# A change to a kernel

A Trainium2 kernel in Tile for eight cores. Each change is traced through the code before it is run; then its result is given, and at the end why.

## The inputs

From the reference program:

~~~python
D_MODEL = 1024
BATCH = 1
SEQ = 1024
DEPTH = 1
CHUNK = 64
D_MIX = D_MODEL
D_ATTN = D_MIX // 2
D_SSM = D_MIX - D_ATTN
HEAD_DIM = 64
N_Q_HEADS = D_ATTN // HEAD_DIM
N_KV_HEADS = 2
GQA_GROUP = N_Q_HEADS // N_KV_HEADS
D_KV = N_KV_HEADS * HEAD_DIM
WINDOW = 128
WINDOW_CHUNKS = WINDOW // CHUNK
SSM_GROUP_CH = 16
N_SSM_GROUPS = D_SSM // SSM_GROUP_CH
SSM_STATE = 64
D_IN_PROJ = D_ATTN + 2 * D_KV + D_SSM
D_FF = 2816
EPS = 1e-6
DT_MIN = 1e-3
DT_MAX = 1e-1
kernel_name = "hymba_swa_sink_s5_macaron"
~~~

The reference program's inputs, by name, type and shape, before any split over the cores:

~~~text
x: bfloat16 [1, 1024, 1024]
ff1_norm: bfloat16 [1, 1024]
ff1_w_gate: bfloat16 [1, 1024, 2816]
ff1_w_up: bfloat16 [1, 1024, 2816]
ff1_w_down: bfloat16 [1, 2816, 1024]
mix_norm: bfloat16 [1, 1024]
w_in: bfloat16 [1, 1024, 1280]
sink: bfloat16 [1, 8]
a_re: bfloat16 [1, 32, 64]
a_im: bfloat16 [1, 32, 64]
b_re: bfloat16 [1, 32, 64, 16]
b_im: bfloat16 [1, 32, 64, 16]
c_re: bfloat16 [1, 32, 16, 64]
c_im: bfloat16 [1, 32, 16, 64]
d_skip: bfloat16 [1, 512]
log_dt: bfloat16 [1, 32]
w_glu: bfloat16 [1, 512, 512]
b_glu: bfloat16 [1, 512]
attn_out_norm: bfloat16 [1, 512]
ssm_out_norm: bfloat16 [1, 512]
w_out: bfloat16 [1, 1024, 1024]
ff2_norm: bfloat16 [1, 1024]
ff2_w_gate: bfloat16 [1, 1024, 2816]
ff2_w_up: bfloat16 [1, 1024, 2816]
ff2_w_down: bfloat16 [1, 2816, 1024]
final_norm: bfloat16 [1024]
~~~

## The kernel

This version passes the check below. Parts that the changes do not touch are left out, as marked.

~~~python
import math
import numpy as np
import concourse.bass as bass
import concourse.tile as tile
from concourse import mybir
from concourse.kernels.custom_comms.operand import DstId, remote_transfer
from concourse.libnrt import (
    PhysicalAddress,
    TRN2_NUM_CORES_PER_NODE,
    get_dma_mask_from_physical,
    logical_to_physical_core_id,
)
F32 = mybir.dt.float32
BF16 = mybir.dt.bfloat16
ALU = mybir.AluOpType
ACT = mybir.ActivationFunctionType
AX = mybir.AxisListType
GROUPS = [list(range(8))]
EPS = 1e-6
D = 1024
KT = 8
NM = 11
DEPTH = 4
MAGIC = 12582912.0
TWO_PI = 6.2831845
NODE = TRN2_NUM_CORES_PER_NODE
SLOT_ALIKE = all(
# ... lines 28 to 30 left out
def exch(tc, cc, dsts, plan, incs, ns=1500):
    recv = cc[0].sems[cc[1]]
    cc[1] += 1
    cc = cc[0]
# ... lines 35 to 83 left out
def kernel(tc, ins, outs):
# ... lines 85 to 89 left out
    V, gp, sp, act = nc.vector, nc.gpsimd, nc.sync, nc.scalar
# ... lines 91 to 97 left out
    tau_np = np.tile(np.concatenate([np.arange(9), np.arange(7, -1, -1), np.arange(128)])[None].astype(np.float32), (128, 1))
# ... lines 99 to 102 left out
    c_flag = nc.inline_tensor(flag_np, name="c_flag")
    with ExitStack() as es:
        wp = es.enter_context(tc.tile_pool(name="wp", bufs=1))
        cp = es.enter_context(tc.tile_pool(name="cp", bufs=1))
        wk = es.enter_context(tc.tile_pool(name="wk", bufs=1))
        sg_pool = es.enter_context(tc.tile_pool(name="sgp", bufs=2))
        PS = bass.MemoryType.PSUM
        pg_ = es.enter_context(tc.tile_pool(name="pg", bufs=2, space=PS))
        pd_ = es.enter_context(tc.tile_pool(name="pd", bufs=2, space=PS))
        pm_ = es.enter_context(tc.tile_pool(name="pm", bufs=4, space=PS))
        def mbank(shape, dt=F32, name="mb"):
            return pm_.tile(shape, dt, tag="m", name=name)
        def dbank():
            return pd_.tile([128, 512], F32, tag="d", name="db")
        def pt2(name, shape, dt=F32):
            return wk.tile(shape, dt, name=name)
        HF = [slice(0, 64), slice(64, 128)]
        OWN, PRT = HF
        mhalf = cp.tile([128, 1], F32, name="mhalf")
        V.memset(mhalf[:], -0.5)
        warm = cp.tile([128, 1], F32, name="warm")
        def gain_bc(nm, src, ld, tag=None):
            t = cp.tile([128, D], BF16, name=nm, tag=tag or nm)
            ld(out=t[:], in_=src.partition_broadcast(128))
            return t
        def gain_half(nm, src, ld):
            t = cp.tile([128, 512], BF16, name=nm)
            for j in range(2):
                ld(out=t[HF[j], :], in_=src[j * 512:(j + 1) * 512].partition_broadcast(64))
            return t
        g1 = gain_bc("g1", ins["ff1_norm"][0], act.dma_start)
        cst = cp.tile([128, 913], BF16, name="cst")
        act.dma_start(out=cst[:], in_=c_cst[:])
        ident = cst[:, 0:128]
        TAU = cst[:, 640:785]
        pid_s = sp.partition_id()
        xin = [cp.tile([128, D], BF16, name="xin%d" % h) for h in range(2)]
        own_t = pid_s * 64
        prt_t = (pid_s // 2) * 128 + ((pid_s + 1) % 2) * 64
        def load_x(h):
            xh = ins["x"][0, 512 * h:512 * (h + 1), :]
            sp.dma_start(out=xin[h][OWN, :], in_=xh[bass.ds(own_t, 64), :])
            sp.dma_start(out=xin[h][PRT, :], in_=xh[bass.ds(prt_t, 64), :])
        xres = [cp.tile([128, 512], BF16, name="xres%d" % h) for h in range(2)]
        def load_xres(h):
            xh = ins["x"][0, 512 * h:512 * (h + 1), :]
            for j in range(2):
                sp.dma_start(out=xres[h][HF[j], :], in_=xh[bass.ds(own_t, 64), j * 512:(j + 1) * 512])
        stg = cp.tile([128, 83], BF16, name="stg")
        cl = cp.tile([32, 2, 128], BF16, name="cl")
        bglr = cp.tile([1, 512], BF16, name="bglr")
        flag = cp.tile([128, 1], F32, name="flag")
        def small_loads_a():
            act.dma_start(out=stg[:, 2:4], in_=ins["a_im"][0].rearrange("(q g) p -> (g p) q", g=2))
            for g in range(2):
                act.dma_start(out=stg[g * 64:(g + 1) * 64, 4:6], in_=ins["log_dt"][0].rearrange("(q g) -> g q", g=2)[g].partition_broadcast(64))
            act.dma_start(out=stg[:, 0:2], in_=ins["a_re"][0].rearrange("(q g) p -> (g p) q", g=2))
        def small_loads_c():
            for h in range(2):
                gp.dma_start(out=stg[h * 64:(h + 1) * 64, 70:71], in_=ins["d_skip"][0].rearrange("(c o) -> c o", o=1))
            gp.dma_start(out=stg[:, 71:75], in_=ins["attn_out_norm"][0].rearrange("(k p) -> p k", p=128))
            gp.dma_start(out=stg[:, 75:79], in_=ins["ssm_out_norm"][0].rearrange("(k p) -> p k", p=128))
            for e in range(2):
                gp.dma_start(out=stg[e * 64:(e + 1) * 64, 79:83], in_=ins["sink"][0].rearrange("(c e) -> e c", e=2)[e].partition_broadcast(64))
            gp.dma_start(out=bglr[:], in_=ins["b_glu"][:])
            pid_g = gp.partition_id()
            gp.dma_start(out=flag[:], in_=c_flag[bass.ds(pid_g, 1), :].partition_broadcast(128).rearrange("p a b -> p (a b)"))
        def small_loads_b():
            for k, nm in enumerate(("b_re", "b_im")):
                gp.dma_start(out=stg[:, 6 + 32 * k:38 + 32 * k].rearrange("p (q h) -> p q h", q=2), in_=ins[nm][0].rearrange("(q g) p h -> (g p) q h", g=2))
            for k, nm in enumerate(("c_re", "c_im")):
                for q in range(2):
                    gp.dma_start(out=cl[q * 16:(q + 1) * 16, k, :].rearrange("h (g p) -> h g p", g=2), in_=ins[nm][0, 2 * q:2 * q + 2].rearrange("g h p -> h g p"))
        flight = []
        def paced(out, in_):
            i = sp.dma_start(out=out, in_=in_)
            if len(flight) >= DEPTH:
                tc.add_manual_dep(
                    i.ins, flight[-DEPTH].ins.name,
                    mybir.DependencyInfo(mybir.DependencyClass.Sync, mybir.DependencyReason.DATA),
                    reason="loads in flight")
            flight.append(i)
        def load_gu(wgd, wud, mid=None):
            gs, us = [], []
            for i in range(6):
                w = 256 if i < 5 else 128
                g = wp.tile([128, KT, w], BF16, tag="ag%d" % i, name="wg%d" % i)
                u = wp.tile([128, KT, w], BF16, tag="au%d" % i, name="wu%d" % i)
                n = 2 if i < 5 else 1
                for t, d in ((g, wgd), (u, wud)):
                    v = d[0, :, i * 256:i * 256 + w].rearrange("(k p) f -> p k f", p=128)
                    for j in range(n):
                        ks = slice(j * KT // n, (j + 1) * KT // n)
                        paced(t[:, ks, :], v[:, ks, :])
                gs.append(g)
                us.append(u)
                if mid and i == 0:
                    mid()
            return gs, us
        def load_d(wdd):
            ds_ = []
            for i in range(6):
                n = 2 if i < 5 else 1
                t = wp.tile([128, n, D], BF16, tag="ad%d" % i, name="wd%d" % i)
                for j in range(n):
                    paced(t[:, j, :], wdd[0, (2 * i + j) * 128:(2 * i + j + 1) * 128, :])
                ds_.append(t)
            return ds_
        small_loads_a()
        load_x(0)
        f1g, f1u = load_gu(ins["ff1_w_gate"], ins["ff1_w_up"], lambda: load_x(1))
        for h in range(2):
            load_xres(h)
        f1d = load_d(ins["ff1_w_down"])
        gmix = gain_half("gmix", ins["mix_norm"][0], paced)
        w_in = wp.tile([128, KT, 1280], BF16, name="w_in")
        w_out = wp.tile([128, KT, D], BF16, name="w_out")
        w_glu = wp.tile([128, 4, 512], BF16, name="w_glu")
        def load_k(t, src, lo, hi, step):
            v = src[0, :, lo:hi].rearrange("(k p) f -> p k f", p=128)
            for k in range(0, t.shape[1], step):
                paced(t[:, k:k + step, lo:hi], v[:, k:k + step, :])
        load_k(w_in, ins["w_in"], 768, 1280, 2)
        load_k(w_in, ins["w_in"], 512, 768, 4)
        load_k(w_in, ins["w_in"], 0, 512, 2)
        load_k(w_glu, ins["w_glu"], 0, 512, 2)
        load_k(w_out, ins["w_out"], 0, D, 1)
        def load_f2():
            g2 = gain_half("g2", ins["ff2_norm"][0], paced)
            f2g, f2u = load_gu(ins["ff2_w_gate"], ins["ff2_w_up"])
            f2d = load_d(ins["ff2_w_down"])
            gf = gain_half("gf", ins["final_norm"][:], paced)
            return g2, f2g, f2u, f2d, gf
        ones = cp.tile([128, 1], BF16, name="ones")
        V.memset(ones[:], 1.0 / 512)
        onesr = cp.tile([1, 64], BF16, name="onesr")
        V.memset(onesr[:], 1.0)
        def rstd_of(ss, rows, eps, name):
            e = wk.tile([128, 1], F32, name=name + "_e")
            r = wk.tile([128, 1], F32, name=name + "_r")
            if len(ss) == 2:
                V.scalar_tensor_tensor(e[rows], ss[0], eps, ss[1], ALU.add, ALU.add)
            else:
                V.tensor_scalar(e[rows], ss[0], eps, None, ALU.add)
            gp.tensor_tensor(r[rows], e[rows], mhalf[rows], ALU.pow)
            return r
        def norm_scale(xt, rows, gbc, h, name, dve=False):
            ss = wk.tile([128, 2], F32, name=name + "_ss")
            xs = wk.tile([128, D], BF16, tag="xs%d" % h, name=name + "_xs")
            for i in range(2):
                sl = slice(i * 512, (i + 1) * 512)
                if dve:
                    V.scalar_tensor_tensor(xs[rows, sl], xt[rows, sl], 1.0 / D, xt[rows, sl], ALU.mult, ALU.mult, accum_out=ss[rows, i:i + 1])
                else:
                    act.activation(xs[rows, sl], xt[rows, sl], ACT.Square, scale=1.0 / 32, accum_out=ss[rows, i:i + 1])
            r = rstd_of([ss[rows, 0:1], ss[rows, 1:2]], rows, EPS, name)
            for i in range(2):
                sl = slice(i * 512, (i + 1) * 512)
                V.scalar_tensor_tensor(xs[rows, sl], xt[rows, sl], r[rows], gbc[rows, sl], ALU.mult, ALU.mult)
            return xs
        pairs = cp.tile([128, 128], F32, name="pairs")
        def norm_sq(xt, h, name):
            ss = wk.tile([128, 1], F32, name=name + "_ss")
            ys = wk.tile([128, 512], BF16, tag="ys%d" % h, name=name + "_ys")
            act.activation(ys[:], xt[:], ACT.Square, scale=1.0 / 32, accum_out=ss[:])
            return ss, ys
        def norm_r(n, name):
            pss = mbank([128, 1])
            nc.tensor.matmul(pss[:], pairs[:], n[0][:], start=True, stop=True)
            return rstd_of([pss[:]], slice(0, 128), EPS, name)
        def norm_y(n, xt, r, gh):
            V.scalar_tensor_tensor(n[1][:], xt[:], r[:], gh[:], ALU.mult, ALU.mult)
            return n[1]
        def norm_own(xt, gh, h, name):
            n = norm_sq(xt, h, name)
            return norm_y(n, xt, norm_r(n, name), gh)
        def transpose_own(ys, dst):
            pt = mbank([128, 4, 128], BF16)
            for a in range(4):
                nc.tensor.transpose(pt[:, a, :], ys[:, a * 128:(a + 1) * 128], ident)
            pv = pt[:].rearrange("p a (b t) -> p a b t", b=2)
            act.copy(dst[:, 0:2], pv[:, 0:2])
            V.tensor_copy(dst[:, 2:4], pv[:, 2:4])
        def transpose_rows(xs, rows, dst):
            n = rows.stop - rows.start
            for i in range(2):
                pt = mbank([128, 4, n], BF16)
                for k in range(4):
                    kt = i * 4 + k
                    nc.tensor.transpose(pt[:, k, :], xs[rows, kt * 128:(kt + 1) * 128], ident[rows, rows])
                if i == 0:
                    act.copy(dst[:, 0:4, :], pt[:])
                else:
                    V.tensor_copy(dst[:, 4:8, :], pt[:])
        def gu(gs, us, xv, hT, i):
            n = 2 if i < 5 else 1
            ps = pg_.tile([128, 2, 2, 128], F32, tag="g", name="ps")
            for b in range(n):
                for j, w in enumerate((gs, us)):
                    for kt in range(KT):
                        nc.tensor.matmul(ps[:, j, b, :], w[i][:, kt, b * 128:(b + 1) * 128], xv(kt), start=(kt == 0), stop=(kt == KT - 1))
            th = sg_pool.tile([128, 2, 128], F32, tag="th", name="th")
            act.activation(th[:, 0:n, :], ps[:, 0, 0:n, :], ACT.Tanh, scale=0.5)
            tm = sg_pool.tile([128, 2, 128], F32, tag="tm", name="tm")
            f2 = lambda ap: ap.rearrange("p b t -> p (b t)")
            V.scalar_tensor_tensor(f2(tm[:, 0:n, :]), f2(th[:, 0:n, :]), 1.0, f2(ps[:, 0, 0:n, :]), ALU.add, ALU.mult)
            V.tensor_tensor(hT[:, 2 * i:2 * i + n, :], tm[:, 0:n, :], ps[:, 1, 0:n, :], ALU.mult)
        X = [wk.tile([128, 512], F32, name="X%d" % h) for h in range(2)]
        T = [wk.tile([128, 512], F32, name="T%d" % h) for h in range(2)]
        def down_steps(ds_, hT, resid, h, snd):
            for j in range(2):
                sl = slice(j * 512, (j + 1) * 512)
                ps = dbank()
                for m in range(NM):
                    nc.tensor.matmul(ps[:], hT[:, m, :], ds_[m // 2][:, m % 2, sl], start=(m == 0), stop=(m == NM - 1))
                    if m == NM - 1:
                        act.copy(snd[PRT, sl], ps[PRT, :])
                        V.scalar_tensor_tensor(T[h][HF[j], :], ps[OWN, :], 0.25, resid[HF[j], :], ALU.mult, ALU.add)
                    yield
        def take(gen, n):
            for _ in range(n):
                next(gen, None)
        def new_snd(h, name):
            return wk.tile([128, D], BF16, tag="xs%d" % h, name=name + "snd")
        def down(ds_, hT, resid, h, snd):
            for _ in down_steps(ds_, hT, resid, h, snd):
                pass
        def swap(snd, h):
            rcv = RCV[h]
            exch(tc, CX[0], [rcv[:]], lambda r: [(r ^ 1, snd[PRT, j * 512:(j + 1) * 512], rcv[HF[j], :], 8) for j in range(2)], 16)
        def join(h):
            V.scalar_tensor_tensor(X[h][:], RCV[h][:], 0.25, T[h][:], ALU.mult, ALU.add)
        def f1_T(h, xs):
            xT = XTB[h][:].rearrange("p (k t) -> p k t", k=KT)
            transpose_rows(xs, slice(0, 128), xT)
            return xT
        def new_h(h):
            return wk.tile([128, NM, 128], BF16, tag="hT%d" % h, name="hT")
        khal = [wk.tile([128, 2, 64], BF16, name="khal%d" % h) for h in range(3)]
        vhal = [wk.tile([64, 128], BF16, name="vhal%d" % h) for h in range(3)]
        V.memset(khal[0][:], 0.0)
        V.memset(vhal[0][:], 0.0)
        RCV = [wk.tile([128, 512], BF16, name="rcv%d" % h) for h in range(2)]
        XTB = [wk.tile([128, D], BF16, name="xTb%d" % h) for h in range(2)]
        CX = [None]
        P = {}
        stf = wk.tile([128, 83], F32, name="stf")
        are, aim, ldt = stf[:, 0:2], stf[:, 2:4], stf[:, 4:6]
        def prep_a():
            V.tensor_copy(stf[:, 0:6], stg[:, 0:6])
            dt_ = pt2("dt_", [128, 2])
            nc.scalar.activation(dt_[:], ldt, ACT.Exp)
            adr = pt2("adr", [128, 2])
            adi = pt2("adi", [128, 2])
            V.tensor_tensor(adr[:], are, dt_[:], ALU.mult)
            V.tensor_tensor(adi[:], aim, dt_[:], ALU.mult)
            def frac(dst, src, shape, name):
                r = pt2(name + "_r", shape)
                V.tensor_scalar(r[:], src, MAGIC, MAGIC, ALU.add, ALU.subtract)
                V.tensor_tensor(dst, src, r[:], ALU.subtract)
            mag = pt2("mag", [128, 2, 17])
            for q in range(2):
                act.activation(mag[:, q, :], TAU[:, 0:17], ACT.Exp, scale=adr[:, q:q + 1])
            yield
            f1 = pt2("f1", [128, 2])
            tt = pt2("tt", [128, 2])
            V.tensor_scalar(tt[:], adi[:], 1.0 / (2 * math.pi), None, ALU.mult)
            frac(f1[:], tt[:], [128, 2], "fr1")
            f8 = pt2("f8", [128, 2])
            t8 = pt2("t8", [128, 2])
            V.tensor_scalar(t8[:], f1[:], 8.0, None, ALU.mult)
            frac(f8[:], t8[:], [128, 2], "fr8")
            NA = 17
            ang = wk.tile([128, 2, 2, 145], F32, tag="pr_", name="ang")
            for q in range(2):
                V.tensor_scalar(ang[:, 0, q, 0:NA], TAU[:, 0:NA], f1[:, q:q + 1], None, ALU.mult)
                V.tensor_scalar(ang[:, 0, q, NA:145], TAU[:, NA:145], f8[:, q:q + 1], None, ALU.mult)
            V.tensor_scalar(ang[:, 1], ang[:, 0], 0.25, None, ALU.add)
            fra = pt2("fra", [128, 2 * 290])
            angf = ang[:].rearrange("p a q t -> p (a q t)")
            frac(fra[:], angf, [128, 580], "fra")
            yield
            tri = pt2("tri", [128, 2, 2, 145])
            nc.scalar.activation(tri[:].rearrange("p a q t -> p (a q t)"), fra[:], ACT.Sin, scale=TWO_PI)
            Lr = pt2("Lr", [128, 2, NA])
            Li = pt2("Li", [128, 2, NA])
            V.tensor_tensor(Lr[:], mag[:], tri[:, 1, :, 0:NA], ALU.mult)
            V.tensor_tensor(Li[:], mag[:], tri[:, 0, :, 0:NA], ALU.mult)
            CO = tri[:, 1, :, NA:145]
            SI = tri[:, 0, :, NA:145]
            r8 = mag[:, :, 8]
            for q in range(2):
                V.tensor_scalar(rsc[:, :, q, 1:64], rsc[:, :, q, 1:64], mag[:, q, 8:9], None, ALU.add)
            P.update(Lr=Lr, Li=Li, CO=CO, SI=SI, r8=r8, rsc=rsc)
        VB = pt2("VB", [128, 2, 2, 4, 2, 64], BF16)
        CL = pt2("CL", [128, 2, 2, 9, 64], BF16)
        Kw = pt2("Kw", [128, 7, 2, 64], BF16)
        rsc = pt2("rsc", [128, 2, 2, 64])
        def prep_b():
            Lr, Li = P["Lr"], P["Li"]
            V.tensor_copy(stf[:, 6:70], stg[:, 6:70])
            bre = stf[:, 6:38].rearrange("p (q h) -> p q h", q=2)
            bim = stf[:, 38:70].rearrange("p (q h) -> p q h", q=2)
            dsk = stf[:, 70:71]
            P["ga"], P["gs"], P["sink"] = stf[:, 71:75], stf[:, 75:79], stf[:, 79:83]
            nr = pt2("nr", [128, 2])
            V.tensor_scalar(nr[:], Lr[:, :, 1], -1.0, None, ALU.add)
            ni = Li[:, :, 1]
            den = pt2("den", [128, 2])
            tq = [pt2("tq%d" % i, [128, 2]) for i in range(4)]
            V.tensor_tensor(den[:], are, are, ALU.mult)
            V.tensor_tensor(tq[0][:], aim, aim, ALU.mult)
            V.tensor_tensor(den[:], den[:], tq[0][:], ALU.add)
            V.reciprocal(den[:], den[:])
            wr = pt2("wr", [128, 2])
            wi = pt2("wi", [128, 2])
            V.tensor_tensor(tq[0][:], nr[:], are, ALU.mult)
            V.tensor_tensor(tq[1][:], ni, aim, ALU.mult)
            V.tensor_tensor(wr[:], tq[0][:], tq[1][:], ALU.add)
            V.tensor_tensor(wr[:], wr[:], den[:], ALU.mult)
            V.tensor_tensor(tq[2][:], ni, are, ALU.mult)
            V.tensor_tensor(tq[3][:], nr[:], aim, ALU.mult)
            V.tensor_tensor(wi[:], tq[2][:], tq[3][:], ALU.subtract)
            V.tensor_tensor(wi[:], wi[:], den[:], ALU.mult)
            def cmul(a_r, a_i, b_r, b_i, shape, name):
                ts = [wk.tile(shape, F32, tag="cm%d" % i, name=name + "t%d" % i) for i in range(4)]
                V.tensor_tensor(ts[0][:], a_r, b_r, ALU.mult)
                V.tensor_tensor(ts[1][:], a_i, b_i, ALU.mult)
                V.tensor_tensor(ts[2][:], a_r, b_i, ALU.mult)
                V.tensor_tensor(ts[3][:], a_i, b_r, ALU.mult)
                return ts
            Br = pt2("Br", [128, 2, 16])
            Bi = pt2("Bi", [128, 2, 16])
            wrb = wr[:].unsqueeze(2).broadcast_to([128, 2, 16])
            wib = wi[:].unsqueeze(2).broadcast_to([128, 2, 16])
            ts = cmul(wrb, wib, bre, bim, [128, 2, 16], "bb")
            V.tensor_tensor(Br[:], ts[0][:], ts[1][:], ALU.subtract)
            V.tensor_tensor(Bi[:], ts[2][:], ts[3][:], ALU.add)
            yield
            for q in range(2):
                lrb = Lr[:, q, 9:17].unsqueeze(2).broadcast_to([128, 8, 16])
                lib = Li[:, q, 9:17].unsqueeze(2).broadcast_to([128, 8, 16])
                brb = Br[:, q, :].unsqueeze(1).broadcast_to([128, 8, 16])
                bib = Bi[:, q, :].unsqueeze(1).broadcast_to([128, 8, 16])
                ts = cmul(lrb, lib, brb, bib, [128, 8, 16], "vb%d" % q)
                for g in range(2):
                    rs = slice(g * 64, (g + 1) * 64)
                    cs = slice((2 * q + g) * 16, (2 * q + g + 1) * 16)
                    tv = [t[rs].rearrange("p (jh jj) h -> p jj jh h", jh=2) for t in ts]
                    V.tensor_tensor(VB[rs, q, 0, :, :, cs], tv[0], tv[1], ALU.subtract)
                    V.tensor_tensor(VB[rs, q, 1, :, :, cs], tv[2], tv[3], ALU.add)
                yield
            BD = pt2("BD", [128, 2, 2, 2, 64], BF16)
            for k in range(2):
                V.tensor_copy(BD[:, :, :, k, :], VB[:, :, :, 3, 1, :])
            pc = mbank([128, 2, 32], BF16)
            for k in range(2):
                nc.tensor.transpose(pc[:, k, :], cl[:, k, :], ident[0:32, 0:32])
            Cc = pt2("Cc", [128, 2, 2, 16])
            V.tensor_copy(Cc[:].rearrange("p k q h -> p k (q h)"), pc[:])
            yield
            for q in range(2):
                lrb = Lr[:, q, 0:9].unsqueeze(2).broadcast_to([128, 9, 16])
                lib = Li[:, q, 0:9].unsqueeze(2).broadcast_to([128, 9, 16])
                crb = Cc[:, 0, q, :].unsqueeze(1).broadcast_to([128, 9, 16])
                cib = Cc[:, 1, q, :].unsqueeze(1).broadcast_to([128, 9, 16])
                ts = cmul(lrb, lib, crb, cib, [128, 9, 16], "cb%d" % q)
                for g in range(2):
                    rs = slice(g * 64, (g + 1) * 64)
                    cs = slice((2 * q + g) * 16, (2 * q + g + 1) * 16)
                    yield
                    V.tensor_scalar(ts[2][rs], ts[2][rs], -1.0, None, ALU.mult)
                    for p_, ia, ib in ((0, 0, 1), (1, 2, 3)):
                        V.tensor_tensor(CL[rs, q, p_, 0, cs], ts[ia][rs, 0, :], ts[ib][rs, 0, :], ALU.subtract)
                        cv = CL[rs, q, p_, 1:9, cs].rearrange("p (ii ih) h -> p ih ii h", ih=2)
                        ca = ts[ia][rs, 1:9, :].rearrange("p (ih ii) h -> p ih ii h", ih=2)
                        cb = ts[ib][rs, 1:9, :].rearrange("p (ih ii) h -> p ih ii h", ih=2)
                        V.tensor_tensor(cv, ca, cb, ALU.subtract)
            gp.tensor_copy(stf[:, 70:83], stg[:, 70:83])
            biast = [pt2("biast0", [128, 4, 128], BF16), cst[:, 128:640].rearrange("p (c k) -> p c k", c=4)]
            gp.tensor_scalar(biast[0][:, :, 0:64], biast[1][:, :, 0:64], flag[:], None, ALU.add)
            gp.tensor_copy(biast[0][:, :, 64:128], biast[1][:, :, 64:128])
            Vw = pt2("Vw", [128, 2, 2, 4, 128], BF16)
            P.update(Vw=Vw, Kw=Kw, CL=CL, bias=biast)
            yield "K"
            pvs = []
            for q in range(2):
                pv = mbank([128, 2, 4, 128], BF16)
                for pr in range(2):
                    for jj in range(4):
                        nc.tensor.transpose(pv[:, pr, jj, :], VB[:, q, pr, jj].rearrange("p a c -> p (a c)"), ident)
                pvs.append(pv)
            yield
            act.copy(Vw[:, 0], pvs[0][:])
            yield
# ... lines 498 to 515 left out
        for h in range(2):
            Ss.append(wk.tile([128, 2, 2, 65], BF16, name="S%d" % h))
            Zs.append(wk.tile([128, 2, 2, 64], F32, name="Z%d" % h))
        V.memset(Ss[0][:, :, :, 0:1], 0.0)
        def t_(name, h, shape, dt=BF16, rows=None):
            one = name in ("rA", "rB", "rR", "pr_", "pn", "pTs", "aT", "asq", "sT", "sF", "ssq", "thg")
            return wk.tile(shape, dt, name="%s%d" % (name, h), tag=name if one else "%s%d" % (name, h))
        M = [{"urcv": wk.tile([128, 8, 32], BF16, name="urcv%d" % h), "zb": wk.tile([128, 4, 64], BF16, name="zb%d" % h)} for h in range(2)]
        def m_n1(h):
            M[h]["n"] = norm_sq(X[h], h, "nm%d" % h)
        def m_n2(h):
            M[h]["r"] = norm_r(M[h]["n"], "nm%d" % h)
        def m_n3(h):
            M[h]["ys"] = norm_y(M[h]["n"], X[h], M[h]["r"], gmix)
        def m_t(h):
            W = M[h]
            xTm4 = t_("xTm", h, [128, 4, 2, 64])
            transpose_own(W["ys"], xTm4)
            W["xTm"] = lambda kt: xTm4[:, kt % 4, kt // 4, :]
        def m_u(h):
            W = M[h]
# ... lines 537 to 550 left out
        def s_u(h):
            ub = M[h]["ub"]
            urcv = M[h]["urcv"]
            exch(
                tc, CX[0], [urcv[:]],
                lambda r: [
                    (d, ub[d % 2 * 64:d % 2 * 64 + 64, d // 2, jh, :], urcv[jh * 64:jh * 64 + 64, r, :], 1)
                    for d in range(8) for jh in range(2)
                ], 16)
        def m_kv(h):
            W = M[h]
# ... lines 562 to 574 left out
        def s_kv(h):
            kown, vt = M[h]["kown"], M[h]["vt"]
            def halo(r):
                to = h if r < 7 else h + 1
                d = (r + 1) % 8
                return [(d, kown[:], khal[to][:], 4), (d, vt[64:128, :], vhal[to][:], 4)]
            if h == 0:
                exch(tc, CX[0], [khal[0][:], vhal[0][:], khal[1][:], vhal[1][:]], halo, 8)
            else:
                exch(tc, CX[0], [khal[1][:], vhal[1][:], khal[2][:], vhal[2][:]], halo, 8)
        def m_q(h):
            W = M[h]
            xTm = W["xTm"]
            pq = mbank([128, 4, 64])
            for c in range(4):
                for kt in range(KT):
                    nc.tensor.matmul(pq[:, c, :], w_in[:, kt, c * 128:(c + 1) * 128], xTm(kt), start=(kt == 0), stop=(kt == KT - 1))
            qT = t_("qT", h, [128, 4, 64])
            act.mul(qT[:], pq[:], 0.125)
            W["qT"] = qT
        def m_ssm(h):
            W = M[h]
            urcv = W["urcv"]
            U = urcv[:].rearrange("p r (k jj) -> p (r k) jj", jj=4)
# ... lines 599 to 608 left out
            A, B, R = t_("rA", h, tb, F32), t_("rB", h, tb, F32), t_("rR", h, tb, F32)
# ... lines 610 to 614 left out
        def m_scan(h):
            W = M[h]
            A, B, R, COb, SIb = (W[k] for k in ("A", "B", "R", "COb", "SIb"))
            S, Z = Ss[h], Zs[h]
            if h == 1:
                car = wk.tile([128, 2, 2], F32, name="car")
# ... lines 621 to 629 left out
        def m_conv(h):
            U, Kw = M[h]["U"], P["Kw"]
            py = mbank([128, 64, 4])
            M[h]["py"] = py
            for dd in (0, 1, 2, 3, -1, -2, -3):
                j0, j1 = max(0, -dd), min(4, 4 - dd)
                nc.tensor.matmul(py[:, :, j0 + dd:j1 + dd], Kw[:, dd + 3].rearrange("p a h -> p (a h)"), U[:, :, j0:j1], start=(dd == 0), stop=False)
        def m_y(h):
            W, CL, S = M[h], P["CL"], Ss[h]
# ... lines 639 to 650 left out
        def s_z(h):
            zf = M[h]["zs"][:].rearrange("p k a b -> p (k a b)")
            zb = M[h]["zb"]
            exch(
                tc, CX[0], [zb[:]],
                lambda r: [
                    (d, zf[:, d * 64:(d + 1) * 64], zb[r % 2 * 64:r % 2 * 64 + 64, r // 2, :], 2) for d in range(8)
                ], 16)
        def m_attn(h):
            W = M[h]
# ... lines 661 to 672 left out
            V.tensor_tensor(mx[:], nmx[:], P["sink"], ALU.max)
            ngm = t_("ngm", h, [128, 4], F32)
            V.tensor_scalar(ngm[:], mx[:], -1.0, None, ALU.mult)
            esk = t_("esk", h, [128, 4], F32)
            V.tensor_tensor(esk[:], P["sink"], mx[:], ALU.subtract)
            pr_ = t_("pr_", h, [128, 4, 128], F32)
            dsum = t_("dsum", h, [128, 4], F32)
            act.activation(esk[:], esk[:], ACT.Exp)
            for c in range(4):
                act.activation(pr_[:, c, :], sc[:, c, :], ACT.Exp, bias=ngm[:, c:c + 1], accum_out=dsum[:, c:c + 1])
            W.update(pr_=pr_, dsum=dsum, esk=esk)
        def m_attn_b(h):
            W = M[h]
            pr_, dsum, esk, vt = W["pr_"], W["dsum"], W["esk"], W["vt"]
            V.tensor_tensor(dsum[:], dsum[:], esk[:], ALU.add)
            V.reciprocal(dsum[:], dsum[:])
            pn = t_("pn", h, [128, 4, 128])
            V.tensor_tensor(pn[:], pr_[:], dsum[:].unsqueeze(2).broadcast_to([128, 4, 128]), ALU.mult)
            pT = mbank([128, 4, 128], BF16)
            for c in range(4):
                nc.tensor.transpose(pT[:, c, :], pn[:, c, :], ident)
            pTs = t_("pTs", h, [128, 4, 128])
            act.copy(pTs[:], pT[:])
            po = mbank([128, 4, 64])
            for kv in range(2):
                for e in range(2):
                    nc.tensor.matmul(po[e * 64:(e + 1) * 64, 2 * kv:2 * kv + 2, :], vt[:, kv * 64:(kv + 1) * 64], pTs[:, 2 * kv:2 * kv + 2, e * 64:(e + 1) * 64], start=True, stop=True)
            asq = t_("asq", h, [128, 4, 64])
            act.activation(asq[:], po[:], ACT.Square)
            aT = t_("aT", h, [128, 4, 64])
            V.tensor_tensor(aT[:], po[:], P["ga"].unsqueeze(2).broadcast_to([128, 4, 64]), ALU.mult)
            W.update(aT=aT, asq=asq)
        if True:
            def branch_r(sq, eps, name):
                pss = mbank([128, 1])
                for hf in HF:
                    for c in range(4):
                        nc.tensor.matmul(pss[hf, :], sq[:, c, :], ones[:], start=(c == 0), stop=(c == 3))
                return rstd_of([pss[:]], slice(0, 128), eps, name)
            def branch_mm(src, w0):
                ps = dbank()
                for j in range(2):
                    for c in range(4):
                        nc.tensor.matmul(ps[HF[j], :], src[:, c, :], w_out[:, w0 + c, j * 512:(j + 1) * 512], start=(c == 0), stop=(c == 3))
                return ps
            def branch_add(ps, r, base, dst):
                V.scalar_tensor_tensor(dst[:], ps[:], r[:], base[:], ALU.mult, ALU.add)
        def m_ao_r(h):
            M[h]["ra"] = branch_r(M[h]["asq"], EPS, "ra%d" % h)
        def m_ao_mm(h):
            M[h]["pa"] = branch_mm(M[h]["aT"], 0)
        def m_ao_add(h):
            branch_add(M[h]["pa"], M[h]["ra"], X[h], T[h])
        def m_glu(h):
            W = M[h]
            zb = W["zb"]
            pgl = mbank([128, 4, 64])
            for nt in range(4):
                nc.tensor.matmul(pgl[:, nt, :], bglr[:, nt * 128:(nt + 1) * 128], onesr[:], start=True, stop=False)
                for m in range(4):
                    nc.tensor.matmul(pgl[:, nt, :], w_glu[:, m, nt * 128:(nt + 1) * 128], zb[:, m, :], start=False, stop=(m == 3))
            W["pgl"] = pgl
        def m_glu_t(h):
            W = M[h]
# ... lines 737 to 747 left out
        def m_go_r(h):
            M[h]["rs"] = branch_r(M[h]["ssq"], 4 * EPS, "rs%d" % h)
        def m_go(h):
            branch_add(branch_mm(M[h]["sT"], 4), M[h]["rs"], T[h], X[h])
        def m_x2a(h):
            M[h]["n"] = norm_sq(X[h], h, "n2%d" % h)
        def m_x2b(h):
            M[h]["y2"] = norm_y(M[h]["n"], X[h], norm_r(M[h]["n"], "n2%d" % h), g2)
        def m_x2(h):
            xT2 = XTB[h][:].rearrange("p (s a b t) -> p s a b t", s=2, a=4, b=2)
            transpose_own(M[h]["y2"], xT2[:, 0])
            M[h]["xT2"] = xT2
        def s_x2(h):
            xT2 = M[h]["xT2"]
            exch(tc, CX[0], [xT2[:, 1]], lambda r: [(r ^ 1, xT2[:, 0], xT2[:, 1], 16)], 16)
        allo = [None]
        def final(h):
            M[h]["yo"] = norm_own(X[h], gf, h, "nf%d" % h)
        def s_final(h):
            al, yo = allo[0], M[h]["yo"]
            exch(tc, CX[0], [al[:, h]], lambda r: [(0, yo[:], al[:, h, r, :], 8)],
                 lambda r: 64 if r == 0 else 0)
        def store(h):
            with tc.If(pid_s == 0):
                for j in range(2):
                    ov = out[0, 512 * h:512 * (h + 1), j * 512:(j + 1) * 512].rearrange("(r t) d -> t r d", t=64)
                    sp.dma_start(out=ov, in_=allo[0][HF[j], h])
        ET = mybir.EngineType
        pb = prep_b()
        ca = ExitStack()
        recv_a = [t[:] for t in khal + vhal + XTB] + [RCV[h][:] for h in range(2)] + [M[h][n][:] for h in range(2) for n in ("urcv", "zb")]
        CX[0] = [ca.enter_context(tc.collective(replica_groups=GROUPS, shared_outs=recv_a, sems=10, stream="a")), 0]
        with tc.manual_schedule(engines={ET.PE, ET.Pool, ET.DVE, ET.Activation}):
            for t in (VB, CL, Kw, rsc):
                V.memset(t[:], 0.0)
            gp.tensor_copy(pairs[:], cst[:, 785:913])
            pa = prep_a()
            rows = slice(0, 128)
            xs0 = norm_scale(xin[0], rows, g1, 0, "n10", dve=True)
            small_loads_b()
            next(pa)
            xT0 = f1_T(0, xs0)
            v0 = lambda kt: xT0[:, kt, :]
            xs1 = norm_scale(xin[1], rows, g1, 1, "n11")
            small_loads_c()
            hA, hB = new_h(0), new_h(1)
            gu(f1g, f1u, v0, hA, 0)
            gu(f1g, f1u, v0, hA, 1)
            xT1 = f1_T(1, xs1)
            v1 = lambda kt: xT1[:, kt, :]
            next(pa)
            gu(f1g, f1u, v1, hB, 0)
            for _ in pa:
                pass
            gu(f1g, f1u, v1, hB, 1)
            next(pb)
            for i in range(2, 4):
                gu(f1g, f1u, v0, hA, i)
                next(pb)
                gu(f1g, f1u, v1, hB, i)
                next(pb)
            for i in range(4, 6):
                gu(f1g, f1u, v0, hA, i)
                next(pb)
            next(pb)
            assert next(pb) == "K"
            sA = new_snd(0, "f10")
            down(f1d, hA, xres[0], 0, sA)
        g2, f2g, f2u, f2d, gf = load_f2()
        xa, xb = [XTB[h][:].rearrange("p (s a b t) -> p s a b t", s=2, a=4, b=2) for h in range(2)]
        va = lambda kt: xa[:, :, kt % 4, kt // 4, :]
        vb = lambda kt: xb[:, :, kt % 4, kt // 4, :]
        def manual():
            return tc.manual_schedule(engines={ET.PE, ET.Pool, ET.DVE, ET.Activation})
        swap(sA, 0)
        sB = new_snd(1, "f11")
        dn = down_steps(f1d, hB, xres[1], 1, sB)
        with manual():
            gu(f1g, f1u, v1, hB, 4)
            gu(f1g, f1u, v1, hB, 5)
            next(pb)
            next(pb)
            join(0)
# ... lines 831 to 909 left out
        allo[0] = wp.tile([128, 2, 8, 512], BF16, tag="w_in", name="allo")
# ... lines 911 to 935 left out
~~~

## The check

Each version is built for the chip and then run in the instruction-level simulator with its race detector on. The run must end, and the outputs must be finite and agree with the reference within bounds. A version can fail by a data race, a semaphore race, a deadlock, NaN or inf, wrong values, a read of memory that it has not written, or a refusal by the build. The simulator fills memory that was never written with NaN and refuses most reads of bytes that still belong to an earlier tile. Tile gives a tile its slot at its first write; tiles of one tag take their slots in the order in which the code first writes them, while other ready work may be reordered; a deadlock over slots is found when the kernel is built. The race detector takes semaphore waits and drains, with what follows from them, as order. Queue order serves between TensorE's matmuls and transposes, except in the row-tile case below; on another engine it does not order a compute instruction's write after an earlier compute instruction's read, whatever the distance. It also counts as data races, when nothing orders them, two engines on one PSUM bank and 32-partition quadrant, reads included; two matmuls from different row tiles of one tiling mode into one bank and quadrant; and two Pool instructions in which different Q7 cores both read or both write the same 16 partitions, the cores being counted from each operand's start partition. A wait on an engine's compute instruction covers its earlier compute instructions. Most reads of SBUF or PSUM bytes last written under another tensor's name are refused, padding included.

## Change 1, to the kernel above

~~~diff
--- before.py
+++ after.py
@@ -120,7 +120,15 @@
         OWN, PRT = HF
         mhalf = cp.tile([128, 1], F32, name="mhalf")
         V.memset(mhalf[:], -0.5)
-        warm = cp.tile([128, 1], F32, name="warm")
+        mone = cp.tile([128, 2], F32, name="mone")
+        V.memset(mone[:], -1.0)
+        wact = cp.tile([128, 1], F32, name="wact")
+        junk = cp.tile([128, 512], BF16, name="junk")
+        V.memset(junk[:], 0.0)
+        def warm(n):
+            ps = pg_.tile([128, 512], F32, tag="g", name="pw")
+            for _ in range(n):
+                nc.tensor.matmul(ps[:], junk[:, 0:128], junk[:], start=True, stop=True)
         def gain_bc(nm, src, ld, tag=None):
             t = cp.tile([128, D], BF16, name=nm, tag=tag or nm)
             ld(out=t[:], in_=src.partition_broadcast(128))
@@ -159,20 +167,19 @@
             act.dma_start(out=stg[:, 0:2], in_=ins["a_re"][0].rearrange("(q g) p -> (g p) q", g=2))
         def small_loads_c():
             for h in range(2):
-                gp.dma_start(out=stg[h * 64:(h + 1) * 64, 70:71], in_=ins["d_skip"][0].rearrange("(c o) -> c o", o=1))
-            gp.dma_start(out=stg[:, 71:75], in_=ins["attn_out_norm"][0].rearrange("(k p) -> p k", p=128))
-            gp.dma_start(out=stg[:, 75:79], in_=ins["ssm_out_norm"][0].rearrange("(k p) -> p k", p=128))
+                sp.dma_start(out=stg[h * 64:(h + 1) * 64, 70:71], in_=ins["d_skip"][0].rearrange("(c o) -> c o", o=1))
+            sp.dma_start(out=stg[:, 71:75], in_=ins["attn_out_norm"][0].rearrange("(k p) -> p k", p=128))
+            sp.dma_start(out=stg[:, 75:79], in_=ins["ssm_out_norm"][0].rearrange("(k p) -> p k", p=128))
             for e in range(2):
-                gp.dma_start(out=stg[e * 64:(e + 1) * 64, 79:83], in_=ins["sink"][0].rearrange("(c e) -> e c", e=2)[e].partition_broadcast(64))
-            gp.dma_start(out=bglr[:], in_=ins["b_glu"][:])
-            pid_g = gp.partition_id()
-            gp.dma_start(out=flag[:], in_=c_flag[bass.ds(pid_g, 1), :].partition_broadcast(128).rearrange("p a b -> p (a b)"))
+                sp.dma_start(out=stg[e * 64:(e + 1) * 64, 79:83], in_=ins["sink"][0].rearrange("(c e) -> e c", e=2)[e].partition_broadcast(64))
+            sp.dma_start(out=bglr[:], in_=ins["b_glu"][:])
+            sp.dma_start(out=flag[:], in_=c_flag[bass.ds(pid_s, 1), :].partition_broadcast(128).rearrange("p a b -> p (a b)"))
         def small_loads_b():
             for k, nm in enumerate(("b_re", "b_im")):
-                gp.dma_start(out=stg[:, 6 + 32 * k:38 + 32 * k].rearrange("p (q h) -> p q h", q=2), in_=ins[nm][0].rearrange("(q g) p h -> (g p) q h", g=2))
+                sp.dma_start(out=stg[:, 6 + 32 * k:38 + 32 * k].rearrange("p (q h) -> p q h", q=2), in_=ins[nm][0].rearrange("(q g) p h -> (g p) q h", g=2))
             for k, nm in enumerate(("c_re", "c_im")):
                 for q in range(2):
-                    gp.dma_start(out=cl[q * 16:(q + 1) * 16, k, :].rearrange("h (g p) -> h g p", g=2), in_=ins[nm][0, 2 * q:2 * q + 2].rearrange("g h p -> h g p"))
+                    sp.dma_start(out=cl[q * 16:(q + 1) * 16, k, :].rearrange("h (g p) -> h g p", g=2), in_=ins[nm][0, 2 * q:2 * q + 2].rearrange("g h p -> h g p"))
         flight = []
         def paced(out, in_):
             i = sp.dma_start(out=out, in_=in_)
@@ -182,7 +189,7 @@
                     mybir.DependencyInfo(mybir.DependencyClass.Sync, mybir.DependencyReason.DATA),
                     reason="loads in flight")
             flight.append(i)
-        def load_gu(wgd, wud, mid=None):
+        def load_gu(wgd, wud, mid=lambda: None, late=lambda: None):
             gs, us = [], []
             for i in range(6):
                 w = 256 if i < 5 else 128
@@ -190,14 +197,16 @@
                 u = wp.tile([128, KT, w], BF16, tag="au%d" % i, name="wu%d" % i)
                 n = 2 if i < 5 else 1
                 for t, d in ((g, wgd), (u, wud)):
+                    if i == 0 and t is u:
+                        mid()
                     v = d[0, :, i * 256:i * 256 + w].rearrange("(k p) f -> p k f", p=128)
                     for j in range(n):
                         ks = slice(j * KT // n, (j + 1) * KT // n)
                         paced(t[:, ks, :], v[:, ks, :])
+                if i == 1:
+                    late()
                 gs.append(g)
                 us.append(u)
-                if mid and i == 0:
-                    mid()
             return gs, us
         def load_d(wdd):
             ds_ = []
@@ -210,7 +219,7 @@
             return ds_
         small_loads_a()
         load_x(0)
-        f1g, f1u = load_gu(ins["ff1_w_gate"], ins["ff1_w_up"], lambda: load_x(1))
+        f1g, f1u = load_gu(ins["ff1_w_gate"], ins["ff1_w_up"], lambda: load_x(1), lambda: (small_loads_b(), small_loads_c()))
         for h in range(2):
             load_xres(h)
         f1d = load_d(ins["ff1_w_down"])
@@ -251,7 +260,7 @@
             xs = wk.tile([128, D], BF16, tag="xs%d" % h, name=name + "_xs")
             for i in range(2):
                 sl = slice(i * 512, (i + 1) * 512)
-                if dve:
+                if dve and i == 0:
                     V.scalar_tensor_tensor(xs[rows, sl], xt[rows, sl], 1.0 / D, xt[rows, sl], ALU.mult, ALU.mult, accum_out=ss[rows, i:i + 1])
                 else:
                     act.activation(xs[rows, sl], xt[rows, sl], ACT.Square, scale=1.0 / 32, accum_out=ss[rows, i:i + 1])
@@ -349,38 +358,42 @@
         stf = wk.tile([128, 83], F32, name="stf")
         are, aim, ldt = stf[:, 0:2], stf[:, 2:4], stf[:, 4:6]
         def prep_a():
-            V.tensor_copy(stf[:, 0:6], stg[:, 0:6])
+            gp.tensor_copy(stf[:, 0:6], stg[:, 0:6])
             dt_ = pt2("dt_", [128, 2])
             nc.scalar.activation(dt_[:], ldt, ACT.Exp)
             adr = pt2("adr", [128, 2])
             adi = pt2("adi", [128, 2])
-            V.tensor_tensor(adr[:], are, dt_[:], ALU.mult)
-            V.tensor_tensor(adi[:], aim, dt_[:], ALU.mult)
-            def frac(dst, src, shape, name):
+            gp.tensor_tensor(adi[:], aim, dt_[:], ALU.mult)
+            def frac(en, dst, src, shape, name):
                 r = pt2(name + "_r", shape)
-                V.tensor_scalar(r[:], src, MAGIC, MAGIC, ALU.add, ALU.subtract)
-                V.tensor_tensor(dst, src, r[:], ALU.subtract)
-            mag = pt2("mag", [128, 2, 17])
-            for q in range(2):
-                act.activation(mag[:, q, :], TAU[:, 0:17], ACT.Exp, scale=adr[:, q:q + 1])
-            yield
+                en.tensor_scalar(r[:], src, MAGIC, MAGIC, ALU.add, ALU.subtract)
+                en.tensor_tensor(dst, src, r[:], ALU.subtract)
             f1 = pt2("f1", [128, 2])
             tt = pt2("tt", [128, 2])
-            V.tensor_scalar(tt[:], adi[:], 1.0 / (2 * math.pi), None, ALU.mult)
-            frac(f1[:], tt[:], [128, 2], "fr1")
+            gp.tensor_scalar(tt[:], adi[:], 1.0 / (2 * math.pi), None, ALU.mult)
+            frac(gp, f1[:], tt[:], [128, 2], "fr1")
             f8 = pt2("f8", [128, 2])
             t8 = pt2("t8", [128, 2])
-            V.tensor_scalar(t8[:], f1[:], 8.0, None, ALU.mult)
-            frac(f8[:], t8[:], [128, 2], "fr8")
+            gp.tensor_scalar(t8[:], f1[:], 8.0, None, ALU.mult)
+            frac(gp, f8[:], t8[:], [128, 2], "fr8")
+            gp.tensor_tensor(adr[:], are, dt_[:], ALU.mult)
+            yield
             NA = 17
             ang = wk.tile([128, 2, 2, 145], F32, tag="pr_", name="ang")
             for q in range(2):
                 V.tensor_scalar(ang[:, 0, q, 0:NA], TAU[:, 0:NA], f1[:, q:q + 1], None, ALU.mult)
                 V.tensor_scalar(ang[:, 0, q, NA:145], TAU[:, NA:145], f8[:, q:q + 1], None, ALU.mult)
             V.tensor_scalar(ang[:, 1], ang[:, 0], 0.25, None, ALU.add)
+            yield
+            mag = pt2("mag", [128, 2, 17])
+            for q in range(2):
+                act.activation(mag[:, q, :], TAU[:, 0:17], ACT.Exp, scale=adr[:, q:q + 1])
             fra = pt2("fra", [128, 2 * 290])
             angf = ang[:].rearrange("p a q t -> p (a q t)")
-            frac(fra[:], angf, [128, 580], "fra")
+            r = pt2("fra_r", [128, 290])
+            for k in (0, 290):
+                V.tensor_scalar(r[:], angf[:, k:k + 290], MAGIC, MAGIC, ALU.add, ALU.subtract)
+                V.tensor_tensor(fra[:, k:k + 290], angf[:, k:k + 290], r[:], ALU.subtract)
             yield
             tri = pt2("tri", [128, 2, 2, 145])
             nc.scalar.activation(tri[:].rearrange("p a q t -> p (a q t)"), fra[:], ACT.Sin, scale=TWO_PI)
@@ -400,51 +413,52 @@
         rsc = pt2("rsc", [128, 2, 2, 64])
         def prep_b():
             Lr, Li = P["Lr"], P["Li"]
-            V.tensor_copy(stf[:, 6:70], stg[:, 6:70])
+            gp.tensor_copy(stf[:, 6:70], stg[:, 6:70])
             bre = stf[:, 6:38].rearrange("p (q h) -> p q h", q=2)
             bim = stf[:, 38:70].rearrange("p (q h) -> p q h", q=2)
             dsk = stf[:, 70:71]
             P["ga"], P["gs"], P["sink"] = stf[:, 71:75], stf[:, 75:79], stf[:, 79:83]
             nr = pt2("nr", [128, 2])
-            V.tensor_scalar(nr[:], Lr[:, :, 1], -1.0, None, ALU.add)
+            gp.tensor_scalar(nr[:], Lr[:, :, 1], -1.0, None, ALU.add)
             ni = Li[:, :, 1]
             den = pt2("den", [128, 2])
             tq = [pt2("tq%d" % i, [128, 2]) for i in range(4)]
-            V.tensor_tensor(den[:], are, are, ALU.mult)
-            V.tensor_tensor(tq[0][:], aim, aim, ALU.mult)
-            V.tensor_tensor(den[:], den[:], tq[0][:], ALU.add)
-            V.reciprocal(den[:], den[:])
+            gp.tensor_tensor(den[:], are, are, ALU.mult)
+            gp.tensor_tensor(tq[0][:], aim, aim, ALU.mult)
+            gp.tensor_tensor(den[:], den[:], tq[0][:], ALU.add)
+            gp.tensor_tensor(den[:], den[:], mone[:], ALU.pow)
             wr = pt2("wr", [128, 2])
             wi = pt2("wi", [128, 2])
-            V.tensor_tensor(tq[0][:], nr[:], are, ALU.mult)
-            V.tensor_tensor(tq[1][:], ni, aim, ALU.mult)
-            V.tensor_tensor(wr[:], tq[0][:], tq[1][:], ALU.add)
-            V.tensor_tensor(wr[:], wr[:], den[:], ALU.mult)
-            V.tensor_tensor(tq[2][:], ni, are, ALU.mult)
-            V.tensor_tensor(tq[3][:], nr[:], aim, ALU.mult)
-            V.tensor_tensor(wi[:], tq[2][:], tq[3][:], ALU.subtract)
-            V.tensor_tensor(wi[:], wi[:], den[:], ALU.mult)
-            def cmul(a_r, a_i, b_r, b_i, shape, name):
-                ts = [wk.tile(shape, F32, tag="cm%d" % i, name=name + "t%d" % i) for i in range(4)]
-                V.tensor_tensor(ts[0][:], a_r, b_r, ALU.mult)
-                V.tensor_tensor(ts[1][:], a_i, b_i, ALU.mult)
-                V.tensor_tensor(ts[2][:], a_r, b_i, ALU.mult)
-                V.tensor_tensor(ts[3][:], a_i, b_r, ALU.mult)
+            gp.tensor_tensor(tq[0][:], nr[:], are, ALU.mult)
+            gp.tensor_tensor(tq[1][:], ni, aim, ALU.mult)
+            gp.tensor_tensor(wr[:], tq[0][:], tq[1][:], ALU.add)
+            gp.tensor_tensor(wr[:], wr[:], den[:], ALU.mult)
+            gp.tensor_tensor(tq[2][:], ni, are, ALU.mult)
+            gp.tensor_tensor(tq[3][:], nr[:], aim, ALU.mult)
+            gp.tensor_tensor(wi[:], tq[2][:], tq[3][:], ALU.subtract)
+            gp.tensor_tensor(wi[:], wi[:], den[:], ALU.mult)
+            def cmul(en, a_r, a_i, b_r, b_i, shape, name):
+                ts = [wk.tile(shape, F32, tag="cm%s%d" % ("v" if en is V else "p", i), name=name + "t%d" % i) for i in range(4)]
+                en.tensor_tensor(ts[0][:], a_r, b_r, ALU.mult)
+                en.tensor_tensor(ts[1][:], a_i, b_i, ALU.mult)
+                en.tensor_tensor(ts[2][:], a_r, b_i, ALU.mult)
+                en.tensor_tensor(ts[3][:], a_i, b_r, ALU.mult)
                 return ts
             Br = pt2("Br", [128, 2, 16])
             Bi = pt2("Bi", [128, 2, 16])
             wrb = wr[:].unsqueeze(2).broadcast_to([128, 2, 16])
             wib = wi[:].unsqueeze(2).broadcast_to([128, 2, 16])
-            ts = cmul(wrb, wib, bre, bim, [128, 2, 16], "bb")
-            V.tensor_tensor(Br[:], ts[0][:], ts[1][:], ALU.subtract)
-            V.tensor_tensor(Bi[:], ts[2][:], ts[3][:], ALU.add)
+            ts = cmul(gp, wrb, wib, bre, bim, [128, 2, 16], "bb")
+            gp.tensor_tensor(Br[:], ts[0][:], ts[1][:], ALU.subtract)
+            gp.tensor_tensor(Bi[:], ts[2][:], ts[3][:], ALU.add)
             yield
             for q in range(2):
                 lrb = Lr[:, q, 9:17].unsqueeze(2).broadcast_to([128, 8, 16])
                 lib = Li[:, q, 9:17].unsqueeze(2).broadcast_to([128, 8, 16])
                 brb = Br[:, q, :].unsqueeze(1).broadcast_to([128, 8, 16])
                 bib = Bi[:, q, :].unsqueeze(1).broadcast_to([128, 8, 16])
-                ts = cmul(lrb, lib, brb, bib, [128, 8, 16], "vb%d" % q)
+                ts = cmul(V, lrb, lib, brb, bib, [128, 8, 16], "vb%d" % q)
+                yield
                 for g in range(2):
                     rs = slice(g * 64, (g + 1) * 64)
                     cs = slice((2 * q + g) * 16, (2 * q + g + 1) * 16)
@@ -466,18 +480,17 @@
                 lib = Li[:, q, 0:9].unsqueeze(2).broadcast_to([128, 9, 16])
                 crb = Cc[:, 0, q, :].unsqueeze(1).broadcast_to([128, 9, 16])
                 cib = Cc[:, 1, q, :].unsqueeze(1).broadcast_to([128, 9, 16])
-                ts = cmul(lrb, lib, crb, cib, [128, 9, 16], "cb%d" % q)
+                ts = cmul(gp, lrb, lib, crb, cib, [128, 9, 16], "cb%d" % q)
                 for g in range(2):
                     rs = slice(g * 64, (g + 1) * 64)
                     cs = slice((2 * q + g) * 16, (2 * q + g + 1) * 16)
-                    yield
-                    V.tensor_scalar(ts[2][rs], ts[2][rs], -1.0, None, ALU.mult)
+                    gp.tensor_scalar(ts[2][rs], ts[2][rs], -1.0, None, ALU.mult)
                     for p_, ia, ib in ((0, 0, 1), (1, 2, 3)):
-                        V.tensor_tensor(CL[rs, q, p_, 0, cs], ts[ia][rs, 0, :], ts[ib][rs, 0, :], ALU.subtract)
+                        gp.tensor_tensor(CL[rs, q, p_, 0, cs], ts[ia][rs, 0, :], ts[ib][rs, 0, :], ALU.subtract)
                         cv = CL[rs, q, p_, 1:9, cs].rearrange("p (ii ih) h -> p ih ii h", ih=2)
                         ca = ts[ia][rs, 1:9, :].rearrange("p (ih ii) h -> p ih ii h", ih=2)
                         cb = ts[ib][rs, 1:9, :].rearrange("p (ih ii) h -> p ih ii h", ih=2)
-                        V.tensor_tensor(cv, ca, cb, ALU.subtract)
+                        gp.tensor_tensor(cv, ca, cb, ALU.subtract)
             gp.tensor_copy(stf[:, 70:83], stg[:, 70:83])
             biast = [pt2("biast0", [128, 4, 128], BF16), cst[:, 128:640].rearrange("p (c k) -> p c k", c=4)]
             gp.tensor_scalar(biast[0][:, :, 0:64], biast[1][:, :, 0:64], flag[:], None, ALU.add)
@@ -688,11 +701,13 @@
             V.reciprocal(dsum[:], dsum[:])
             pn = t_("pn", h, [128, 4, 128])
             V.tensor_tensor(pn[:], pr_[:], dsum[:].unsqueeze(2).broadcast_to([128, 4, 128]), ALU.mult)
+            warm(3)
             pT = mbank([128, 4, 128], BF16)
             for c in range(4):
                 nc.tensor.transpose(pT[:, c, :], pn[:, c, :], ident)
             pTs = t_("pTs", h, [128, 4, 128])
             act.copy(pTs[:], pT[:])
+            warm(2)
             po = mbank([128, 4, 64])
             for kv in range(2):
                 for e in range(2):
@@ -783,34 +798,33 @@
             gp.tensor_copy(pairs[:], cst[:, 785:913])
             pa = prep_a()
             rows = slice(0, 128)
+            act.activation(wact[:], mhalf[:], ACT.Exp)
+            warm(22)
             xs0 = norm_scale(xin[0], rows, g1, 0, "n10", dve=True)
-            small_loads_b()
+            next(pa)
             next(pa)
             xT0 = f1_T(0, xs0)
             v0 = lambda kt: xT0[:, kt, :]
+            warm(4)
+            next(pa)
             xs1 = norm_scale(xin[1], rows, g1, 1, "n11")
-            small_loads_c()
             hA, hB = new_h(0), new_h(1)
+            for _ in pa:
+                pass
             gu(f1g, f1u, v0, hA, 0)
-            gu(f1g, f1u, v0, hA, 1)
             xT1 = f1_T(1, xs1)
             v1 = lambda kt: xT1[:, kt, :]
-            next(pa)
             gu(f1g, f1u, v1, hB, 0)
-            for _ in pa:
-                pass
-            gu(f1g, f1u, v1, hB, 1)
             next(pb)
-            for i in range(2, 4):
+            for i in range(1, 4):
                 gu(f1g, f1u, v0, hA, i)
-                next(pb)
+                if i > 1:
+                    next(pb)
                 gu(f1g, f1u, v1, hB, i)
                 next(pb)
-            for i in range(4, 6):
-                gu(f1g, f1u, v0, hA, i)
-                next(pb)
+            gu(f1g, f1u, v0, hA, 4)
             next(pb)
-            assert next(pb) == "K"
+            gu(f1g, f1u, v0, hA, 5)
             sA = new_snd(0, "f10")
             down(f1d, hA, xres[0], 0, sA)
         g2, f2g, f2u, f2d, gf = load_f2()
~~~

### Trace

1. The hunks in order.
- `warm` turns from a `cp` tile into a function that writes a PSUM tile of tag "g". New tiles are `mone` [128,2], `wact` [128,1] and `junk` [128,512] BF16.
- `small_loads_c` and `small_loads_b` move from `gp` to `sp` queues (`stg`, `cl`, `bglr`, `flag`).
- `load_gu` gains `late`, calls `mid` earlier, and the loads are called there.
- `norm_scale` splits its squares between DVE and ACT.
- `prep_a` moves small work to Pool, gains a yield, and `fra_r` shrinks to [128,290].
- `prep_b` moves the small algebra, the "bb" cmul, and the whole "cb" block (`CL` writes) to Pool. Tag `cm` splits into `cmv`/`cmp`. The yields change.
- `m_attn_b` gains `warm(3)` and `warm(2)`.
- The first manual block is reordered and the assert on "K" is dropped.

2. `warm`: `matmul(ps[:], junk[:, 0:128], junk[:], start=True, stop=True)`. The output is 128 × 512 fp32 = 2048 bytes, one bank. `pg` has two, `pd` two and `pm` four, eight in all, unchanged. `junk` is written whole by `V.memset(junk[:], 0.0)`. The 22 writes of one tile are all TensorE and one row tile, so queue order serves.
Can a slot wait close a cycle? `warm(22)` takes slot 0 and `warm(4)` slot 1. `gu` hA 0 takes slot 0 after matmuls earlier on its own queue, and hB 0 takes slot 1. A later `warm(3)` waits for an earlier `gu` tile whose readers (`Tanh`, the two V operations) are issued inside that `gu`, before it. Among the printed users of tag "g", no cycle exists.

3. Loads. Does an HWDGE copy meet a cast, which the Trainium skill's DMA page ties to GpSimd? `small_loads_a` already loads `a_im` into BF16 `stg` from `act`, and `x` goes into BF16 from `sp`; this fits BF16 inputs. `flag` is F32; `flag_np` is made in left-out lines, so its dtype is not shown. `pid_s` is an `sp` value and is now used on `sp`. Columns 6:70 and 70:83 are loaded at i == 1 of `load_gu`, traced before `stf` copies read them. `late=lambda: None` serves the second `load_gu`.

4. `norm_scale`: i = 0 writes `xs[:, 0:512]`, `ss[:,0]` on V; i = 1 writes the other half and `ss[:,1]` on ACT with scale 1/32, whose square is 1/1024 = 1/D. Values agree.

5. `prep_a` yields: after `adr` (1), after `ang` (2), after `fra` (3). The calls are next, next, next, then the loop to the end. `f1` and `f8` come from Pool before V reads them as scalars. `dt_` from ACT precedes `adi`, and `adr` precedes `mag`. `r` [128,290] serves k = 0 and k = 290: 290 + 290 = 580, the width of `fra`. Does the second write of `r` overtake the first read? It is one tile, so Tile tracks that WAR. `tri`, `Lr` and `rsc` follow, and `P.update` runs before `next(pb)`, which needs `P["Lr"]`.

6. `prep_b` yields: Br/Bi 1; q = 0 gives 2, 3; q = 1 gives 4, 5; `Cc` 6; "K" 7. Calls: after hB 0, one; i = 1 one (2); i = 2 two (4); i = 3 two (6); after hA 4, one (7). The seventh meets "K", so the later `next(pb)` calls start where they did before. `Kw`, `CL` and `Vw` enter `P` on time.

7. `gp.tensor_tensor(den[:], den[:], mone[:], ALU.pow)`: both [128,2], full partitions, with `mone` set to -1 by V. `rstd_of` already uses pow on Pool. The base is |a|², so -1 gives the reciprocal. The Pool instructions up to "bb" start at partition 0 and span 128, so core k always owns 16k..16k+15.

8. The "cb" block on Pool has operands with `rs = slice(g * 64, (g + 1) * 64)`. For g = 0 the start is 0 and cores 0–3 serve 0–63. For g = 1 the operands start at 64. By the check, cores count from the operand's start, so core 0 serves 64–79, core 1 serves 80–95, up to core 3 for 112–127. In a full 128-partition operation core 4 serves 64–79. The Trainium skill's GPSIMD page warns that consecutive Pool instructions are no barrier between cores; a wait on the producer's semaphore is needed.

9. Trip q = 0 into g = 1. Is `ts[2][rs]` at start 64 ordered after cmul's full writes? It reads `ts[2]`, a true dependency that Tile gives a wait. The fourth cmul operation (`ts[3]`) is waited on by g = 0's `p_ = 1` subtraction, earlier on the queue. This join is ordered by data.

10. Trip q = 0, g = 1 into q = 1. The last five Pool instructions are the negate of `ts[2]`, then `CL` row 0 and `cv` from `ts[0], ts[1]`, then `CL` row 0 and `cv` from `ts[2], ts[3]`. Next comes `en.tensor_tensor(ts[0][:], a_r, b_r, ALU.mult)` in tag `cmp0`. That tag has one slot, so the write waits for accessors of the old `ts[0]`, the third of the five at the latest. The fourth and fifth touch `ts[2]`, `ts[3]` and `CL`, none of which the new instruction touches. In them cores 0–3 read and write 64–127; in the new one cores 4–7 do. No printed dependency orders the pair.

11. The end of the block. After q = 1, g = 1, p_ = 1 comes `gp.tensor_copy(stf[:, 70:83], stg[:, 70:83])`, full range. It reads `stg`, loaded long before, and writes `stf` columns that no `cb` instruction uses. The last `cv` has core 0 reading `ts[2]`, `ts[3]` and writing `CL` on 64–79; the copy has core 4 reading and writing 64–79. Is there a later-met wait? The copy depends on the DMAs and on nothing from the `CL` work. By data the pair is unordered on either side.
The bytes differ (`CL` against `stf`), but the check's rule names the same 16 partitions, and counts two reads too. The pair meets the rule as worded, if nothing orders it.

12. Step 10 needs one correction of strength: it rests on which accessor the slot release waits for; if the release of a neighbouring tag covered more, that pair might close. Step 11 has no slot in it, so it stands alone. Before the change, these `rs` operations were on V, and the printed Pool operations spanned all partitions.

13. Remaining places. The V `VB` operations keep their partitions; `cmv` and `cmp` are separate slots, so V and Pool do not wait on each other there. Space grows by about 1 KiB for `junk` and about 2 KiB for the split `cm` tags, less 1160 bytes of `fra_r`; the total cannot be formed. `wact` is written and never read.

14. Weighing. Sequencing, values, PSUM and slots come out sound in the printed lines. The one likely fault found is the half-partition `CL` work on Pool beside full-range Pool operations: core 0 and core 4 both use partitions 64–79, and by data nothing orders them at the `stf` copy. What stays uncertain is whether the detector compares partitions alone, as worded, or also wants shared bytes. The forecast is a data race.

Verdict before the run: it fails with a data race (chance of passing: 30 in 100).

### Result

The version passed the check.

## Why change 1 passed

A near version was refused by the build:

~~~text
AssertionError: tensor_tensor on nc.gpsimd: divide with in0 dt.float32, in1 dt.float32 and out dt.float32 has no Pool-engine datapath: with a floating-point out the Pool engine runs only pow, or add, subtract and mult on floating-point inputs (neuron-cc: NCC_IBIR766 "the Pool engine only supports pow/add/subtract/mult for float TensorTensor", or NCC_IXCG966 / NCC_IXCG083 when in0 is a 32- or 64-bit integer); use nc.vector.tensor_tensor
~~~

From that version to this one:

~~~diff
--- before.py
+++ after.py
@@ -121,4 +121,6 @@
         mhalf = cp.tile([128, 1], F32, name="mhalf")
         V.memset(mhalf[:], -0.5)
+        mone = cp.tile([128, 2], F32, name="mone")
+        V.memset(mone[:], -1.0)
         wact = cp.tile([128, 1], F32, name="wact")
         junk = cp.tile([128, 512], BF16, name="junk")
@@ -389,5 +391,8 @@
             fra = pt2("fra", [128, 2 * 290])
             angf = ang[:].rearrange("p a q t -> p (a q t)")
-            frac(V, fra[:], angf, [128, 580], "fra")
+            r = pt2("fra_r", [128, 290])
+            for k in (0, 290):
+                V.tensor_scalar(r[:], angf[:, k:k + 290], MAGIC, MAGIC, ALU.add, ALU.subtract)
+                V.tensor_tensor(fra[:, k:k + 290], angf[:, k:k + 290], r[:], ALU.subtract)
             yield
             tri = pt2("tri", [128, 2, 2, 145])
@@ -422,4 +427,5 @@
             gp.tensor_tensor(tq[0][:], aim, aim, ALU.mult)
             gp.tensor_tensor(den[:], den[:], tq[0][:], ALU.add)
+            gp.tensor_tensor(den[:], den[:], mone[:], ALU.pow)
             wr = pt2("wr", [128, 2])
             wi = pt2("wi", [128, 2])
@@ -427,9 +433,9 @@
             gp.tensor_tensor(tq[1][:], ni, aim, ALU.mult)
             gp.tensor_tensor(wr[:], tq[0][:], tq[1][:], ALU.add)
-            gp.tensor_tensor(wr[:], wr[:], den[:], ALU.divide)
+            gp.tensor_tensor(wr[:], wr[:], den[:], ALU.mult)
             gp.tensor_tensor(tq[2][:], ni, are, ALU.mult)
             gp.tensor_tensor(tq[3][:], nr[:], aim, ALU.mult)
             gp.tensor_tensor(wi[:], tq[2][:], tq[3][:], ALU.subtract)
-            gp.tensor_tensor(wi[:], wi[:], den[:], ALU.divide)
+            gp.tensor_tensor(wi[:], wi[:], den[:], ALU.mult)
             def cmul(en, a_r, a_i, b_r, b_i, shape, name):
                 ts = [wk.tile(shape, F32, tag="cm%s%d" % ("v" if en is V else "p", i), name=name + "t%d" % i) for i in range(4)]
~~~

The place where the near version failed is the reciprocal that moved from `V.reciprocal(den[:], den[:])` to Pool. The near version had no such line. It divided by `den` twice instead, with `gp.tensor_tensor(wr[:], wr[:], den[:], ALU.divide)` and the same for `wi`. The build refused a float32 `divide` on `nc.gpsimd`: with a floating-point out, a `tensor_tensor` on Pool runs only pow, or add, subtract and mult on floating-point inputs. That rule decides the near version and comes from the message. The other hunk, which splits the work on `fra` in two, is on V in both versions and has no part in the refusal.

In this version `gp.tensor_tensor(den[:], den[:], mone[:], ALU.pow)` forms the reciprocal, with `mone` [128, 2] filled with -1.0, and both divisions become `ALU.mult`. All are in the permitted set; `rstd_of` already ran `ALU.pow` on Pool.

The half-partition `CL` work on Pool also held. Its `g = 1` operands start at 64, so core 0 serves partitions that core 4 wrote in `cmul`, but those reads and the in-place negate of `ts[2]` depend on `cmul`'s writes, and Tile orders them. The copy into `stf[:, 70:83]` shares no bytes with `ts` or `CL`. Likely something orders it after the `CL` work; no message states this.

On a chip. No chip run of this version is shown, and a pass in the simulator leaves that open.

The trace in hindsight. Step 11 carried the false forecast with "The pair meets the rule as worded." The wording fits the pair only when nothing orders them, and the run reported no race. It noted that "The bytes differ" and still counted `CL` or `ts` against `stf` and `stg`. That partitions alone suffice rested on the check's wording, and step 14 left it open. The pass shows that this pair was not reported, likely because something orders it, though the operands printed, `ts[2]`, `ts[3]` and `CL` against `stf` and `stg`, name different tiles.

Step 10 states its dependencies correctly, but its pair too shares only partitions: its fourth and fifth instructions touch nothing that the new `ts[0]` write touches. The later writes of `ts[2]` and `ts[3]` reuse their slots and so wait for the old readers. Step 12 then called the step 11 pair independent support, and step 14 made it the one fault while doubting the detector's test; its forecast of a data race was false.

Step 7 was sound: it found the pow legal by its precedent in `rstd_of`. The yield count of step 6 and the byte sums of step 13 recount correctly.

To carry over. When elementwise work moves to Pool, check each float `tensor_tensor` against pow, add, subtract and mult. For operands that start at another partition, look for a pair on the same 16 partitions that nothing orders. A pair that shares partitions is by itself no ground for a forecast here: by the printed lines this version holds one and passed, and the check counts it only when nothing orders it.
